# A change to a kernel

A Trainium2 kernel in raw Bass. Each change is traced through the code before it is run; then its result is given, and at the end why.

## The inputs

From the reference program:

~~~python
D_MODEL = 2048
BATCH = 1
SEQ = 256
DEPTH = 1
CHUNK = 64
Q_BLOCK = 128
HEAD_DIM = 128
D_MIX = D_MODEL
D_SB = D_MIX // 2
D_CH = D_MIX - D_SB
N_HEADS_SB = D_SB // HEAD_DIM
N_HEADS_CH = D_CH // HEAD_DIM
LEFT_CHUNKS = 8
BAND = LEFT_CHUNKS + 1
REL_CLIP = 256
N_REL = REL_CLIP + CHUNK
D_IN = 4 * D_SB + 4 * D_CH
NORM_EPS = 1e-6
NEG_BIG = -1e30
MLA_NOPE = 128
MLA_ROPE = 64
MLA_V = 128
MLA_HEADS = D_MODEL // MLA_V
MLA_Q_RANK = 768
MLA_KV_RANK = 512
MLA_QK = MLA_NOPE + MLA_ROPE
ROPE_THETA = 10000.0
SWA_HEAD_DIM = 64
SWA_HEADS = D_MODEL // SWA_HEAD_DIM
SWA_KV_HEADS = 4
SWA_GROUP = SWA_HEADS // SWA_KV_HEADS
WINDOW = 128
BLOCK = 128
REL_BUCKETS = 32
REL_MAX_DIST = 128
D_FF = 5632
CONV_WIDTH = 3
EPS = 1e-6
NEG = -1e30
MLA_IN = MLA_Q_RANK + MLA_KV_RANK + MLA_ROPE
SWA_Q = SWA_HEADS * SWA_HEAD_DIM
SWA_KV = SWA_KV_HEADS * SWA_HEAD_DIM
N_BRANCH = 2
IN_COLS = MLA_IN + SWA_Q + 2 * SWA_KV + N_BRANCH * D_MODEL
_drawn_inputs = setup_inputs
def setup_inputs(seed=0):
    out = dict(first_inputs(seed))
    for name, value in second_inputs(seed + 1).items():
        if name != "x":
            out[name + "_2"] = value
    return out
def setup_inputs(seed=0):
    import zlib
    import numpy as np
    out = dict(_drawn_inputs(seed))
    spreads = {}
    factors = {'norm_g': 6.122,
     'q_norm_g': 8.0,
     'k_norm_g': 8.0,
     'rel_bias': 8.0,
     'g_q_lat_2': 50.392,
     'g_kv_lat_2': 23.096,
     'sinks_2': 56.128,
     'conv_b_2': 200.0,
     'c_2': 3.509,
     'w_ada_2': 3.298,
     'b_ada_2': 8.0,
     'g_pre_mix_2': 8.0,
     'g_post_mix_2': 8.0,
     'w_in_2': 4.818,
     'w_uq_2': 5.144,
     'w_ukv_2': 4.839,
     'rel_bias_2': 44.38,
     'w_o_2': 4.82,
     'g_pre_ffn_2': 8.0,
     'g_post_ffn_2': 8.0,
     'w_up_2': 4.689,
     'conv_w_2': 4.679,
     'w_down_2': 4.686}
    for name, (base, spread) in spreads.items():
        noise = np.random.default_rng([zlib.crc32(name.encode()), seed]).standard_normal(out[name].shape)
        drawn = base * np.exp(spread * noise) if base else spread * noise
        out[name] = __import__('jax').numpy.asarray(drawn.astype(out[name].dtype))
    for name, factor in factors.items():
        out[name] = (out[name] * factor).astype(out[name].dtype)
    return out
~~~

## The kernel

This version passes the check below. Parts that the changes do not touch are left out, as marked.

~~~python
from contextlib import ExitStack, contextmanager
import numpy as np
import concourse.bass as bass
from concourse import mybir
F32 = mybir.dt.float32
F32R = mybir.dt.float32r
BF16 = mybir.dt.bfloat16
ALU = mybir.AluOpType
ACT = mybir.ActivationFunctionType
AX = mybir.AxisListType
ds = bass.ds
P = 128
SEQ = 256
ST = SEQ // P
D = 2048
KT = D // P
PANEL = 512
SLOTS = KT // 2
# ... lines 19 to 22 left out
HD = 128
# ... lines 24 to 27 left out
MLA_H, ROPE, Q_RANK, KV_RANK = 16, 64, 768, 512
QT, VT = Q_RANK // P, KV_RANK // P
# ... lines 30 to 37 left out
C_ADA, C_CONVB, C_CONVW = 128, 256, 384
PARAM_ROWS = [108, 96, FT * 2, FT * 2, FT * 2, FT * 2]
SH1, SC1, GT1, SH2, SC2, GT2 = range(6)
class Tally:
# ... lines 42 to 47 left out
        if self.i is not None and key in self.stride:
# ... lines 49 to 52 left out
    def ready(self, sem, k=1):
        return self._next(("ready", sem.name), k) + self.credits.get(sem.name, 0)
    def free(self, sem, k=1):
        return self._next(("free", sem.name), k)
    def skip(self, sem, k=1, what="ready"):
        self._next((what, sem.name), k)
# ... lines 59 to 64 left out
        before = dict(self.count)
# ... lines 66 to 74 left out
def block_kernel(nc, x, norm_g, w_in, q_norm_g, k_norm_g, rel_bias, w_out, c_2, w_ada_2, b_ada_2,
# ... lines 76 to 79 left out
    with ctx:
# ... lines 81 to 89 left out
        def sem(name):
            s = ctx.enter_context(nc.semaphore(name))
            semaphores[name] = s
            return s
# ... lines 94 to 97 left out
        aT_hi, aT_lo = aT[:, :, 0, :], aT[:, :, 1, :]
# ... lines 99 to 102 left out
        def rows(at, width):
            return arena[:, at:at + ST * width].rearrange("p (s n) -> p s n", s=ST)
        X = rows(0, D)
# ... lines 106 to 130 left out
        qkT = sb("qkT", [P, 2 * SEQ])
        s_sb = sb("s_sb", [P, 2, 384])
        pT = sb("pT", [P, 2, 384])
        bias = sb("bias", [P, 1024])
        cosT, sinT = [bias[:, 384 + SEQ * j:384 + SEQ * (j + 1)].rearrange("p (s n) -> p s n", s=ST) for j in range(2)]
        stage_r, tmp_r = stage[:, :, 0, :], stage[:, :, 1, :]
        krT = [qkT[:, SEQ * e:SEQ * (e + 1)] for e in range(2)]
        qrT = s_sb[:, 1, 0:SEQ]
        kv_inv = pT[:, 0, 0:SEQ]
# ... lines 140 to 145 left out
        ones = sb("ones", [P, P])
        col = sb("col", [P, 6 * P])
        mod = sb("mod", [P, 6, KT])
        silu_c = sb("silu_c", [P, KT])
        gains = sb("gains", [P, 4, KT])
# ... lines 151 to 162 left out
        PS = ctx.enter_context(nc.psum_tensor("PS", [P, 8, 512], F32))
        B_T, B_S0, B_S1, B_P, B_O = 2, 3, 4, 5, 7
        B_G = 6
        B_UP1 = 4
        B_Z = ((4, 3), (6, 5))
        table = qkT[0:BUCKETS + 1, 0:SWA_H]
        hot = pT[0:BUCKETS + 1, 0, 0:383]
        expanded = pT[0:SWA_H, 1, 0:383]
        conv_g = [s_sb[:, 0, 0:SEQ], pT[:, 0, 0:SEQ]]
        conv_u = [s_sb[:, 1, 0:SEQ], pT[:, 1, 0:SEQ]]
# ... lines 173 to 178 stand in the diff
        hi_ready, lo_ready = sem("hi_ready"), sem("lo_ready")
        chunk_used = sem("chunk_used")
        acc_ready = sem("acc_ready")
        acc_free = [sem("acc_free0"), sem("acc_free1")]
        gate_ready = sem("gate_ready")
        gates_used = sem("gates_used")
        ada_landed = [sem("ada_landed0"), sem("ada_landed1")]
# ... lines 186 to 198 left out
        act_step, dve_step, pool_step = sem("act_step"), sem("dve_step"), sem("pool_step")
        var_ready, std_ready = sem("var_ready"), sem("std_ready")
        x2_ready = sem("x2_ready")
        rows_ready = sem("rows_ready")
        rows_T = sem("rows_T")
        aT_hi_ready, aT_ready = sem("aT_hi_ready"), sem("aT_ready")
# ... lines 205 to 218 left out
        k_acc, k_out, v_acc, v_out = sem("k_acc"), sem("k_out"), sem("v_acc"), sem("v_out")
        kv_diag, kv_spread, kv_inv_ready = sem("kv_diag"), sem("kv_spread"), sem("kv_inv_ready")
        acc_zeroed, row_landed, ffn_row_landed = sem("acc_zeroed"), sem("row_landed"), sem("ffn_row_landed")
        spread_done, g_read, g_copied = sem("spread_done"), sem("g_read"), sem("g_copied")
        conv_b, conv_sum = sem("conv_b"), sem("conv_sum")
        conv_a, conv_d, conv_s, y_done = sem("conv_a"), sem("conv_d"), sem("conv_s"), sem("y_done")
        y_hi, y_ready = sem("y_hi"), sem("y_ready")
# ... lines 226 to 231 stand in the diff
        def part_of(buf, m, width):
            if width == PANEL:
                return buf[:, m % RING, :]
            if width == UQ:
                return buf[:, m % RING, 0:UQ]
            return buf[:, m % RING, :].rearrange("p (k n) -> p k n", k=2)[:, :, 0:width]
        def lat_width(m):
# ... lines 239 to 248 left out
        COLUMNS = ((0, 1), (2, 3), (4,), (5,), (6,), (7,), (), ())
# ... lines 250 to 255 left out
        N_PANELS = 16 + 4 + 3 + 1 + 4 + 4 + 4 + 4
        UQ, N_UQ, N_UKV = 4 * (HD + ROPE), 4 * QT, 4 * VT
        @block.sync
        def _(sp):
# ... lines 260 to 273 left out
            def load_chunk(w, j, c0, first=False, width=PANEL):
                load(w[2 * P * j:2 * P * (j + 1), ds(c0, width)].rearrange("(k p) n -> p k n", p=P), first)
# ... lines 276 to 280 left out
            def panel(w, c0, following, beside=None, width=PANEL):
                for slot in range(SLOTS):
                    if slot + RING < SLOTS:
                        load_chunk(w, slot + RING, c0, width=width)
# ... lines 285 to 300 left out
            for j, (a, b) in enumerate(X_PIECES):
                sp.dma_start(X[:, :, a:b], x[0, :, a:b].rearrange("(s p) n -> p s n", p=P)).then_inc(x_landed[j], 16)
# ... lines 303 to 309 left out
            def chunk_bias(h):
# ... lines 311 to 313 left out
                for q0 in (0, CHUNK):
                    first, end = 2 * P * b + CHUNK - q0, 2 * P * (b + 1)
                    src = bass.AP(rel_bias.tensor, h * N_REL, [[1, CHUNK], [1, end - first]])
                    sp.dma_start(bias[q0:q0 + CHUNK, first:end], src).then_inc(bias_landed[b], 16)
# ... lines 318 to 387 left out
            for k, (s, b) in enumerate(FINAL_ORDER):
# ... lines 389 to 393 left out
                sp.dma_start(out[0, s * P:(s + 1) * P, cols], X[:, s, cols]).then_inc(stored, 16)
            sp.wait_ge(stored, 16 * 4 * ST)
        @block.gpsimd
        def _(pool):
# ... lines 398 to 407 left out
            nc.gpsimd.memset(bias[:], NEG).then_inc(pool_step, 1)
# ... lines 409 to 436 left out
            pool.wait_ge(acc_free[1], credits["acc_free1"] + 9)
# ... lines 438 to 441 left out
            pool.wait_ge(rows_T, 8 + 8)
            for s in range(ST):
                nc.gpsimd.dma_start(X[:, s, :], x[0, s * P:(s + 1) * P, :]).then_inc(x_again, 16)
            pool.wait_ge(s_read, credits["s_read"] + N_B)
            nc.gpsimd.memset(bias[:, 0:384], 0.0).then_inc(pool_step, 1)
            pool.wait_ge(pool_step, 15)
            select(bias[:, 0:P], ALU.is_ge, 0, 1, -1, NEG).then_inc(mask_ready, 1)
            select(bias[:, 2 * P:3 * P], ALU.is_ge, 0, 1, -1, NEG).then_inc(mask_ready, 1)
            def rope(dst, src, heads, done):
# ... lines 451 to 457 left out
                nc.gpsimd.tensor_tensor(dst[:, :, 0:w], src, cosT[:, :, 0:w], ALU.mult).then_inc(pool_step, 1)
                pool.wait_ge(pool_step, T.ready(pool_step))
                nc.gpsimd.tensor_tensor(dst[:, :, 0:w], dst[:, :, 0:w], tmp_r[:, :, 0:w], ALU.add).then_inc(done, 1)
# ... lines 461 to 467 left out
            pool.wait_ge(rows_ready, 4)
            for s in range(ST):
                nc.gpsimd.dma_start(x1_dram[s * P:(s + 1) * P, :], X[:, s, :]).then_inc(x_saved, 16)
            pool.wait_ge(rope_landed, 64)
            pool.wait_ge(acc_free[1], credits["acc_free1"] + 16 + 4 + 3)
# ... lines 473 to 486 left out
            T.skip(qk_transposed, N_B, "free")
# ... lines 488 to 500 left out
            pool.wait_ge(acc_free[1], credits["acc_free1"] + 16 + 4 + 4 + 1)
            def window_bias(pair):
# ... lines 503 to 505 left out
                nc.gpsimd.dma_start(bias[:, 2 * BAND * b:2 * BAND * (b + 1)].rearrange("p (e n) -> p e n", e=2), src)\
                    .then_inc(win_landed[b], 16)
            stage_swa(0, 0)
            T.skip(bias_used, N_B, "free")
# ... lines 510 to 524 left out
            for s in range(ST):
                nc.gpsimd.dma_start(X[:, s, :], x1_dram[s * P:(s + 1) * P, :]).then_inc(x_again, 16)
            pool.wait_ge(rows_T, 8 + 8 + 8 + 5 + 8)
# ... lines 528 to 530 left out
            pool.wait_ge(rows_ready, 8)
            nc.gpsimd.dma_start(G_FFN, bass.AP(g_post_ffn_2.tensor, 0, [[0, P], [1, D]])).then_inc(ffn_row_landed, 16)
        @block.scalar
        def _(act):
            T = Tally(act, credits)
            n = [0]
            def split(width=PANEL):
                m = n[0]
                n[0] += 1
                act.wait_ge(landed[m % RING], T.ready(landed[m % RING], 16))
                act.wait_ge(chunk_used, T.free(chunk_used))
                nc.scalar.activation(part_of(w_hi, m, width), part_of(raw, m, width), ACT.Copy).then_inc(hi_ready, 1)
            for at, src in ((C_NORM, norm_g), (C_C, c_2)):
                act.dma_start(PARAM[at:at + KT, 0, :], src.rearrange("a (r n) -> (a r) n", n=P)).then_inc(norm_landed, 16)
            give(act, "qkT_full", "pT_full", "sb_qkT", "sb_w_done")
            nc.scalar.preload_act_table_set("natural_log_exp_and_others")
# ... lines 547 to 553 stand in the diff
                act.wait_ge(std_ready, T.ready(std_ready))
                r = stat[:, 8 + at:8 + at + n]
                nc.scalar.activation(r, stat[:, at:at + n], ACT.Ln).then_inc(act_step, 1)
                act.wait_ge(act_step, T.ready(act_step))
                nc.scalar.activation(r, r, ACT.Exp, scale=-0.5).then_inc(var_ready, 1)
            def columns_hi(j, dst, gain=None, shift=None, banks=B_T):
                act.wait_ge(rows_T, T.ready(rows_T))
                bank = PS[:, banks + j % 4, :]
                if gain is None:
                    last = nc.scalar.activation(dst[:, 2 * j:2 * j + 2, :], bank.rearrange("p (k t) -> p k t", k=2),
                                                ACT.Copy)
                else:
                    for k in range(2):
                        last = nc.scalar.activation(dst[:, 2 * j + k, :], bank[:, SEQ * k:SEQ * (k + 1)],
                                                    ACT.Identity, bias=shift(2 * j + k), scale=gain(2 * j + k))
                last.then_inc(aT_hi_ready, 1)
            def first_panel(*columns, out=None, **banks):
                for slot in range(SLOTS):
                    for j in COLUMNS[slot]:
                        columns_hi(j, *columns, **banks)
                    if out is not None and slot == SLOTS - 1:
                        out()
                    split()
            def after_T(kind, j=0):
                act.wait_ge(qk_transposed, T.ready(qk_transposed))
                act.wait_ge(scores_done, T.free(scores_done))
                if kind == "mla":
                    T.skip(scores_done, 1, "free")
                    nc.scalar.activation(qrT, PS[:, B_S1, 0:SEQ], ACT.Copy).then_inc(qkT_full, 1)
                    return
                if kind == "b":
                    nc.scalar.activation(qkT[:, 0:SEQ], PS[:, B_T, 0:SEQ], ACT.Copy, scale=col[:, C_QN:C_QN + 1])
                    last = nc.scalar.activation(qkT[:, SEQ:], PS[:, B_T, SEQ:], ACT.Copy, scale=col[:, C_KN:C_KN + 1])
                else:
                    w = SEQ if kind == "swa" and j else 2 * SEQ
                    last = nc.scalar.activation(qkT[:, 0:w], PS[:, B_T, 0:w], ACT.Copy)
                last.then_inc(qkT_full, 1)
            def after_S(kind, i=None, j=None):
# ... lines 592 to 596 left out
                for e in range(n):
                    if kind == "swa":
                        nc.scalar.activation(by_tile(12)[:, :, e], by_tile(4)[:, :, e], ACT.Exp,
                                             bias=sink[:, ds(i * 8 + (2 * j + e), 1)])
                    for t, (a, b) in enumerate(((0, P), (P, 384))):
                        last = nc.scalar.activation(s_sb[:, e, a:b], s_sb[:, e, a:b], ACT.Exp,
                                                    bias=smx[:, 4 + n * t + e:5 + n * t + e],
                                                    accum_out=smx[:, 8 + n * t + e:9 + n * t + e])
                last.then_inc(p_done, 1)
            def after_P(kind):
                act.wait_ge(p_transposed, T.ready(p_transposed))
                act.wait_ge(o_ready, T.free(o_ready))
                for e in range(2 if kind == "swa" else 1):
                    last = nc.scalar.activation(pT[:, e, :], PS[:, B_P + e, 0:384], ACT.Copy)
                last.then_inc(pT_full, 1)
            def squares_b(p):
                for s in range(ST):
                    act.wait_ge(acc_free[s], T.ready(acc_free[s]))
                    for j in range(PANEL // HD):
                        nc.scalar.activation(full[:, 0:HD], QKV_B[:, s, ds(p * PANEL + j * HD, HD)], ACT.Square,
                                             accum_out=mean_b[:, s, ds(p * (PANEL // HD) + j, 1)]).then_inc(act_step, 1)
                        act.wait_ge(act_step, T.ready(act_step))
            def sb_T():
                act.wait_ge(sb_transposed, T.ready(sb_transposed))
                act.wait_ge(sb_zdone, T.free(sb_zdone))
                nc.scalar.activation(qkT[:, 0:SEQ], PS[:, B_T, 0:SEQ], ACT.Copy, scale=float(HD ** -0.5))
                nc.scalar.activation(qkT[:, SEQ:], PS[:, B_T, SEQ:], ACT.Copy).then_inc(sb_qkT, 1)
            def sb_Z(b):
# ... lines 625 to 632 left out
                for e, w in ((0, SEQ), (1, P)):
                    last = nc.scalar.activation(s_sb[:, e, 0:w], s_sb[:, e, 0:w], ACT.Ln, bias=1.0)
                last.then_inc(sb_ln, 1)
            def sb_C(b):
# ... lines 637 to 639 left out
                nc.scalar.activation(pT[:, 1, 0:P], PS[:, B_Z[b][1], 0:P], ACT.Exp).then_inc(sb_w_done, 1)
# ... lines 641 to 647 left out
            def copy_out(dst, chunks=SLOTS, row_scale=None):
                for s in range(ST):
                    products(s, chunks)
                    d = dst(s)
                    nc.scalar.activation(d, PS[:, s, 0:d.shape[-1]], ACT.Copy,
                                         scale=row_scale(s) if row_scale else 1.0).then_inc(acc_free[s], 1)
            def gate(func, gates=GATES[1], row_scale=None):
# ... lines 655 to 657 left out
                for s in range(ST):
                    products(s)
                    nc.scalar.activation(gates[:, s, :], PS[:, s, :], func,
                                         scale=row_scale(s) if row_scale else 1.0).then_inc(acc_free[s], 1)
# ... lines 662 to 753 left out
            def x1_squares(p):
                for s in range(ST):
                    act.wait_ge(acc_free[s], T.ready(acc_free[s]))
# ... lines 757 to 775 left out
            for slot in range(SLOTS):
                if slot == SLOTS - 1:
                    for s in range(ST):
                        products(s)
                        nc.scalar.activation(KR[:, s, :], PS[:, s, LAT - 2 * PANEL - ROPE:LAT - 2 * PANEL], ACT.Copy)
                        nc.scalar.activation(LATR[:, s, 2 * PANEL:LAT], PS[:, s, 0:LAT - 2 * PANEL], ACT.Copy)\
                            .then_inc(acc_free[s], 1)
# ... lines 783 to 795 left out
            for g in range(4):
                for k in range(QT):
# ... lines 798 to 806 left out
                    if g == 0 and k < 4:
                        part, s = divmod(k, ST)
                        act.wait_ge(acc_free[s], 1 + 16 + 4 + 3)
# ... lines 810 to 833 left out
            T.skip(acc_ready, 4)
            T.skip(chunk_used, 4 * SLOTS)
# ... lines 836 to 849 left out
            first_panel(aT_hi, out=first_squares)
# ... lines 851 to 855 left out
            def x2_square(j):
                s, half = j // 2, j % 2
                act.wait_ge(x2_ready, j + 1)
                square(X[:, s, 1024 * half:1024 * (half + 1)], squares[:, 2 * s + half:2 * s + half + 1])
# ... lines 860 to 876 left out
            def cross(b, bank, parts=(0, 1)):
                if b == 0 and 1 in parts:
                    act.wait_ge(chunk_used, T.ready(chunk_used, SLOTS))
                for k in parts:
                    last = nc.scalar.activation(halves[b][k], PS[:, bank + 2 * k, SEQ:2 * SEQ], ACT.Copy)
                last.then_inc(conv_b, 1)
            def taps(pair, b, summed=None):
                act.wait_ge(conv_sum, summed or T.ready(conv_sum))
                act.wait_ge(y_done, T.free(y_done))
                for k, (dst, tile) in enumerate(((conv_g[b], pair), (conv_u[b], pair + FT))):
                    last = nc.scalar.activation(dst, halves[b][k], ACT.Identity,
                                                bias=col[:, ds(tile + C_CONVB, 1)],
# ... lines 889 to 893 left out
            def y_split(kt, slot):
                nc.scalar.activation(aT_hi[:, slot, :], YT[:, ds(kt, 1), :].rearrange("p a t -> p (a t)"),
                                     ACT.Copy).then_inc(y_hi, 1)
            def up_panel(before, odd, last=False):
                for slot in range(SLOTS):
# ... lines 899 to 901 left out
                    if slot < 2:
                        cross(slot, (0 if odd else B_UP1) + slot)
                    if slot in (4, 5):
                        silu(slot - 4)
                        if last:
                            y_split(slot - 4, slot - 4)
                    if last and slot == 6:
                        act.wait_ge(spread_done, 3)
                        nc.scalar.activation(ADA_GT2, PS[:, 0:4, :].rearrange("p b n -> p (b n)"), ACT.Copy)\
                            .then_inc(g_copied, 1)
# ... lines 912 to 918 stand in the diff
                up_panel(i * 4 + 2, False)
            up_panel(40, True, last=True)
            for b in range(2):
                cross(b, B_UP1 + b, (1,))
            split()
            for b in range(2):
                taps(42 + b, b, credits["conv_sum"] + FT + 2)
# ... lines 926 to 952 left out
            for k, (s, b) in enumerate(BY_PE):
                act.wait_ge(fin_sum, k + 1)
                nc.scalar.activation(X[:, s, PANEL * b:PANEL * (b + 1)], PS[:, 4 * s + b, :],
                                     ACT.Copy).then_inc(fin_act, 1)
        @block.vector
        def _(dve):
            T = Tally(dve, credits)
            n = [0]
            def split(width=PANEL):
                m = n[0]
                n[0] += 1
                dve.wait_ge(hi_ready, T.ready(hi_ready))
                nc.vector.tensor_tensor(part_of(w_lo, m, width), part_of(raw, m, width),
                                        part_of(w_hi, m, width).bitcast(F32), ALU.subtract).then_inc(lo_ready, 1)
            def link(ins):
                ins.then_inc(dve_step, 1)
                dve.wait_ge(dve_step, T.ready(dve_step))
# ... lines 970 to 976 left out
            def gated(s, squares=False):
                if squares:
                    dve.wait_ge(gate_ready, T.ready(gate_ready))
                else:
                    dve.wait_ge(acc_free[s], T.ready(acc_free[s]))
                if s == 0:
                    T.skip(acc_ready)
                else:
                    T.skip(chunk_used, SLOTS)
            def copy_out(dst, chunks=SLOTS):
                for s in range(ST):
                    products(s, chunks)
                    d = dst(s)
                    nc.vector.tensor_copy(d, PS[:, s, 0:d.shape[-1]]).then_inc(acc_free[s], 1)
            def scaled_out(dst):
                for s in range(ST):
                    products(s)
                    nc.vector.tensor_scalar(dst(s), PS[:, s, :], stat[:, 8 + s:9 + s], None, ALU.mult)\
                        .then_inc(acc_free[s], 1)
# ... lines 996 to 1001 left out
            def ada(acc, half, kt):
# ... lines 1003 to 1007 left out
                nc.vector.scalar_tensor_tensor(out=part, in0=ada_raw[:, j, :], scalar=silu_c[:, ds(kt, 1)],
                                               in1=part, op0=ALU.mult, op1=ALU.add).then_inc(ada_done, 1)
# ... lines 1010 to 1016 left out
            def mod_sums(part, bank):
# ... lines 1018 to 1021 left out
                nc.vector.tensor_tensor(mod[:, part, :], total, col[:, C_ADA + KT * part:C_ADA + KT * (part + 1)],
                                        ALU.add).then_inc(mod_ready, 1)
                T.skip(mod_ready)
            def gain(j, g, part):
                dve.wait_ge(mod_ready, T.ready(mod_ready, 0))
                nc.vector.scalar_tensor_tensor(out=gains[:, j, :], in0=mod[:, part, :], scalar=1.0,
                                               in1=col[:, g:g + KT], op0=ALU.add, op1=ALU.mult).then_inc(mod_ready, 1)
# ... lines 1029 to 1043 left out
            def row_mean(s, parts):
# ... lines 1045 to 1047 left out
                nc.vector.tensor_scalar(v, v, 1.0 / D, EPS, ALU.mult, ALU.add).then_inc(std_ready, 1)
# ... lines 1049 to 1051 left out
            def diagonals(at, n=ST):
# ... lines 1053 to 1055 left out
                last.then_inc(rows_ready, 2)
            def columns_lo(j, dst, hi, gain=None, shift=None, banks=B_T):
                dve.wait_ge(aT_hi_ready, T.ready(aT_hi_ready))
                bank = PS[:, banks + j % 4, :]
                if gain is not None and shift is None:
# ... lines 1061 to 1064 left out
                    last.then_inc(aT_ready, 1)
                    T.skip(aT_ready)
                    return
                if gain is not None:
                    dve.wait_ge(aT_ready, T.ready(aT_ready, 0))
# ... lines 1070 to 1073 left out
                    bank = full
                nc.vector.tensor_tensor(dst[:, 2 * j:2 * j + 2, :], bank.rearrange("p (k t) -> p k t", k=2),
                                        hi[:, 2 * j:2 * j + 2, :].bitcast(F32), ALU.subtract).then_inc(aT_ready, 1)
# ... lines 1077 to 1081 left out
            def first_panel(beside, *columns, out=None, **banks):
                for slot in range(SLOTS):
                    for j in COLUMNS[slot]:
                        columns_lo(j, *columns, **banks)
                    if out is not None and slot == SLOTS - 1:
                        out()
                    split()
                    beside(slot)
            def softmax(kind, scale, i=None, j=None):
# ... lines 1091 to 1119 left out
                if kind == "swa":
                    nc.vector.scalar_tensor_tensor(
                        out=smx[:, 4:8].rearrange("p (t e) -> p t e", t=ST), in0=top, scalar=-1.0,
                        in1=minus_sink[:, :, ds(i * 8 + 2 * j, 2)], op0=ALU.mult, op1=ALU.min).then_inc(nm_full, 1)
                else:
                    nc.vector.tensor_scalar(smx[:, 4:6], smx[:, 0:2], -1.0, None, ALU.mult).then_inc(nm_full, 1)
# ... lines 1126 to 1143 left out
            def stage_b(h):
# ... lines 1145 to 1147 left out
                nc.vector.tensor_tensor(stage[:], src, r, ALU.mult).then_inc(stage_full, 1)
# ... lines 1149 to 1214 left out
            nc.vector.tensor_copy(expanded, PS[0:SWA_H, B_S0, 0:383]).then_inc(win_ready, 1)
# ... lines 1216 to 1219 left out
            nc.vector.tensor_scalar(v, v, 1.0 / HD, EPS, ALU.mult, ALU.add).then_inc(mean_b_ready, 1)
# ... lines 1221 to 1269 left out
            nc.vector.nop().then_inc(rows_ready, 2)
            OUTP = dict(**DP, **ADA)
            dve.wait_ge(acc_zeroed, 2)
            def add_out(c0):
                dve.wait_ge(x_again, 32)
                for s in range(ST):
                    products(s)
                    nc.vector.tensor_tensor(X[:, s, ds(c0, PANEL)], X[:, s, ds(c0, PANEL)], PS[:, s, :],
                                            ALU.add).then_inc(acc_free[s], 1)
# ... lines 1279 to 1370 left out
            def gate_mla(p):
                for s in range(ST):
                    gated(s)
                    o = QO(s, p)
                    last = nc.vector.tensor_tensor(o, o, GATES[1][:, s, :].rearrange("p (h n) -> p h n", h=4), ALU.mult)
                last.then_inc(gates_used, 1)
            for s in range(ST):
                T.skip(acc_free[s], 4 + 4 + 4)
# ... lines 1379 to 1384 left out
            def gate_swa(p):
                for s in range(ST):
                    gated(s)
                    o = QS[:, s, ds(p * PANEL, PANEL)]
                    link(nc.vector.tensor_tensor(o, o, GATES[1][:, s, :], ALU.mult))
                    o = o.rearrange("p (h n) -> p h n", h=4)
                    last = nc.vector.tensor_tensor(o, o, QO(s, p), ALU.add)
# ... lines 1392 to 1402 left out
            nc.vector.nop().then_inc(rows_ready, 2)
            def o_slot(slot):
                ada_piece(ADA_SH2[1], 0, slot, 8)
                if slot in (3, 6):
# ... lines 1407 to 1410 left out
                    nc.vector.tensor_tensor(B_MIX[:, cols], PS[:, B_G:B_G + 2, :].rearrange("p b n -> p (b n)"),
                                            B_MIX[:, cols], ALU.add).then_inc(g_read, 1)
                    dve.wait_ge(g_read, half + 1)
                    link(nc.vector.tensor_tensor(G_MIX[:, cols], B_MIX[:, cols], G_MIX[:, cols], ALU.mult))
            def o_out(i, rows=range(ST)):
                cols = slice(PANEL * i, PANEL * (i + 1))
                for s in rows:
                    gated(s, squares=True)
                    nc.vector.tensor_tensor(MIX[:, s, cols], PS[:, 2 * (i % 2) + s, :], G_MIX[:, cols],
                                            ALU.mult).then_inc(acc_free[s], 1)
            dve.wait_ge(acc_zeroed, 5)
            first_panel(o_slot, aT_lo, aT_hi, out=lambda: o_out(0))
# ... lines 1423 to 1432 left out
            def residual(s):
                inverse_rms(s, 1)
                dve.wait_ge(acc_free[s], 1 + N_PANELS)
                for half in range(2):
                    cols = slice(1024 * half, 1024 * (half + 1))
                    nc.vector.scalar_tensor_tensor(out=X[:, s, cols], in0=MIX[:, s, cols], scalar=stat[:, 8 + s:9 + s],
                                                   in1=X[:, s, cols], op0=ALU.mult, op1=ALU.add).then_inc(x2_ready, 1)
            dve.wait_ge(x_again, 64)
            for s in range(ST):
                row_mean(s, 4)
                o_out(3, [s])
                residual(s)
            split()
            mod_columns(SH2)
# ... lines 1447 to 1452 stand in the diff
                for k in parts:
                    last = nc.vector.tensor_tensor(halves[b][k], PS[:, bank + 2 * k, 0:SEQ], halves[b][k], ALU.add)
                last.then_inc(conv_sum, 1)
            def taps(pair, b):
                dve.wait_ge(conv_a, T.ready(conv_a))
                for tap, shift in ((1, 1), (0, 2)):
                    for k, (dst, tile) in enumerate(((conv_g[b], pair), (conv_u[b], pair + FT))):
                        last = nc.vector.scalar_tensor_tensor(
                            out=dst[:, shift:SEQ], in0=halves[b][k][:, 0:SEQ - shift],
                            scalar=col[:, ds(tile + (C_CONVW + P * tap), 1)], in1=dst[:, shift:SEQ],
                            op0=ALU.mult, op1=ALU.add)
                    if tap:
                        link(last)
                last.then_inc(conv_d, 1)
            def product(pair, b):
                dve.wait_ge(conv_s, T.ready(conv_s))
                nc.vector.tensor_tensor(YT[:, ds(pair, 1), :].rearrange("p a t -> p (a t)"), conv_g[b], conv_u[b],
                                        ALU.mult).then_inc(y_done, 1)
            def y_split(kt, slot):
                dve.wait_ge(y_hi, T.ready(y_hi))
                nc.vector.tensor_tensor(aT_lo[:, slot, :], YT[:, ds(kt, 1), :].rearrange("p a t -> p (a t)"),
                                        aT_hi[:, slot, :].bitcast(F32), ALU.subtract).then_inc(y_ready, 1)
            def up_panel(before, odd, kt=None, last=False):
                for slot in range(SLOTS):
# ... lines 1477 to 1480 left out
                    if last and slot == 7:
                        for b in range(2):
                            sums(b, B_UP1 + b, (0,))
                    if slot in (1, 2):
                        sums(slot - 1, (0 if odd else B_UP1) + slot - 1)
                    if slot in (3, 4):
                        taps(before + (slot - 3), slot - 3)
                    if slot in (5, 6):
# ... lines 1489 to 1496 stand in the diff
                up_panel(i * 4, True, i * 2)
                up_panel(i * 4 + 2, False, i * 2 + 1)
            with T.loop(2, **UP) as i:
                up_panel(i * 4 + 32, True)
                up_panel(i * 4 + 34, False)
            up_panel(40, True, last=True)
            for b in range(2):
                sums(b, B_UP1 + b, (1,))
# ... lines 1505 to 1521 left out
            link(nc.vector.tensor_tensor(G_FFN, ADA_GT2, G_FFN, ALU.mult))
# ... lines 1523 to 1535 left out
            def gained(s, b):
                dve.wait_ge(bank_squared, 4 * s + b + 1)
                nc.vector.tensor_tensor(H_FFN[:, s, PANEL * b:PANEL * (b + 1)], PS[:, 4 * s + b, :],
                                        G_FFN[:, PANEL * b:PANEL * (b + 1)], ALU.mult).then_inc(h_ready, 1)
            def mean_square(s):
                dve.wait_ge(bank_squared, 4 * s + 4)
                v = stat[:, s:s + 1]
                link(nc.vector.tensor_reduce(v, squares[:, 4 * s:4 * s + 4], AX.X, ALU.add))
                nc.vector.tensor_scalar(v, v, 1.0 / D, EPS, ALU.mult, ALU.add).then_inc(std_ready, 1)
            def final(s, b):
                cols = slice(PANEL * b, PANEL * (b + 1))
                nc.vector.scalar_tensor_tensor(out=X[:, s, cols], in0=H_FFN[:, s, cols], scalar=stat[:, 8 + s:9 + s],
                                               in1=X[:, s, cols], op0=ALU.mult, op1=ALU.add).then_inc(fin_ready, 1)
# ... lines 1549 to 1561 left out
            nc.vector.tensor_scalar(diag[:, 1, :], ident[:], stat[:, 9:10], None, ALU.mult).then_inc(fin_diag, 1)
# ... lines 1563 to 1568 left out
        def _(pe):
# ... lines 1570 to 1573 left out
            def three(dst, a_hi, a_lo, w_h, w_l, first, last):
                passes = ((a_hi, w_h), (a_hi, w_l), (a_lo, w_h))
                for j, (l, r) in enumerate(passes):
                    mm = pe.matmul(dst, l, r, start=first and j == 0, stop=last and j == 2)
                return mm
            def chunk(slot, kts, a_hi=None, a_lo=None, width=PANEL, k0=0, bank=0, wait=True):
# ... lines 1580 to 1585 left out
                for s in range(ST):
                    if slot == 0 and wait:
                        pe.wait_ge(acc_free[s], T.free(acc_free[s]))
                    for k in range(2):
                        kt = 2 * slot + k
                        mm = three(PS[:, bank + s, 0:width], a_hi[:, k0 + kt, s * P:(s + 1) * P], a_lo[:, k0 + kt, s * P:(s + 1) * P],
                                   wh[:, k, 0:width], wl[:, k, 0:width], kt == 0, kt == kts - 1)
                    if slot == kts // 2 - 1 and s == 0:
                        mm.then_inc(acc_ready, 1)
                mm.then_inc(chunk_used, 1)
            def row_by_row(slots, bank):
                at = [(n[0] + j) % RING for j in range(len(slots))]
                n[0] += len(slots)
                for s in range(ST):
                    for slot, m in zip(slots, at):
# ... lines 1601 to 1604 left out
                        for k in range(2):
                            kt = 2 * slot + k
                            mm = three(PS[:, bank + s, :], aT_hi[:, kt, s * P:(s + 1) * P], aT_lo[:, kt, s * P:(s + 1) * P],
                                       wh[:, k, :], wl[:, k, :], False, kt == KT - 1)
                        if s == 1:
                            mm.then_inc(chunk_used, 1)
                        elif slot == SLOTS - 1:
                            mm.then_inc(acc_ready, 1)
            def keep_busy(n, bank):
                for _ in range(n):
                    pe.transpose(PS[:, bank, 0:P], ident[:], ident[:])
            def transpose_group(j, src, scale=None, banks=B_T):
                for k in range(2):
                    for s in range(ST):
                        dst = PS[:, banks + j % 4, SEQ * k + P * s:SEQ * k + P * (s + 1)]
                        if scale is None:
                            tr = pe.transpose(dst, src(s, 2 * j + k), ident[:])
                        else:
                            tr = pe.matmul(dst, src(s, 2 * j + k), diag[:, scale(2 * j + k) + s, :], start=True,
                                           stop=True)
                tr.then_inc(rows_T, 1)
            def first_panel(src, scale=None, banks=B_T, step=None):
                def plain(slot, columns):
                    columns(slot + 1)
                    chunk(slot, KT)
                step = step or plain
                pe.wait_ge(rows_ready, T.ready(rows_ready, 2))
                base = T.ready(aT_ready, 8) - 8
                for j in range(4):
                    transpose_group(j, src, scale, banks)
                for slot in range(SLOTS):
                    step(slot, lambda n: pe.wait_ge(aT_ready, base + n))
                    if slot < 4:
                        transpose_group(slot + 4, src, scale, banks)
            def spread(acc, bank, parts):
                for b, part in enumerate(parts):
                    mm = pe.matmul(PS[:, bank + b, :], ones[:], acc[:, PANEL * part:PANEL * (part + 1)], start=True,
                                   stop=True)
                mm.then_inc(spread_done, 1)
# ... lines 1644 to 1648 left out
            def ada_reduce(acc):
                for k in range(KT):
                    mm = pe.matmul(PS[:, B_O, k:k + 1], acc[:, P * k:P * (k + 1)], ones[:, 0:1], start=True, stop=True)
                mm.then_inc(ada_cols, 1)
# ... lines 1653 to 1664 left out
            def mla_S(i, j):
# ... lines 1666 to 1669 left out
                for t in range(ST):
# ... lines 1671 to 1673 left out
                    mm = pe.matmul(dst, qrT[:, P * t:P * (t + 1)], krT[j % 2][:, 0:P * (t + 1)], start=False, stop=True)
                mm.then_inc(scores_done, 1)
            def head_S(kind):
                pe.wait_ge(qkT_full, T.ready(qkT_full))
                pe.wait_ge(s_read, T.free(s_read))
                for e in range(2 if kind == "swa" else 1):
                    p0, p1 = (SWA_D * e, SWA_D * (e + 1)) if kind == "swa" else (0, P)
                    for t in range(ST):
                        dst = PS[:, B_S0 + e, P * t:P * t + P * (t + 1)]
                        mm = pe.matmul(dst, qkT[p0:p1, P * t:P * (t + 1)], qkT[p0:p1, SEQ:SEQ + P * (t + 1)],
                                       start=True, stop=True)
                mm.then_inc(scores_done, 1)
# ... lines 1686 to 1692 left out
            def head_O(kind, v, heads=1, w=HD):
                pe.wait_ge(pT_full, T.ready(pT_full))
                pe.wait_ge(o_done, T.free(o_done))
                for e in range(heads):
# ... lines 1697 to 1699 left out
                    mm = pe.matmul(dst, pT[:, e, 2 * P:3 * P], v(1), start=False, stop=True)
                mm.then_inc(o_ready, 1)
# ... lines 1702 to 1724 left out
            def sb_O(h):
# ... lines 1726 to 1730 left out
                pe.matmul(PS[:, B_O, HD:2 * HD], pT[:, 1, 0:P], v(1), start=False, stop=True).then_inc(sb_o_ready, 1)
# ... lines 1732 to 1739 left out
            base = T.ready(aT_ready, 8) - 8
# ... lines 1741 to 1744 left out
            for slot in range(SLOTS):
                pe.wait_ge(aT_ready, base + slot + 1)
# ... lines 1747 to 1755 left out
            pe.matmul(PS[0:SWA_H, B_S0, 0:383], table, hot, start=True, stop=True).then_inc(win_cols, 1)
# ... lines 1757 to 1805 left out
            pe.wait_ge(acc_free[0], 1 + 16)
            pe.wait_ge(acc_free[1], 1 + 16)
# ... lines 1808 to 1823 left out
            base = T.ready(aT_ready, 5) - 5
            for slot in range(SLOTS):
                chunk(slot, KT)
                if slot < 5:
                    if slot == 4:
                        pe.wait_ge(aT_ready, base + 1)
                    transpose_group(slot, lambda s, k: LATR[:, s, P * k:P * (k + 1)])
            pe.wait_ge(aT_ready, base + 5)
# ... lines 1832 to 1835 left out
            def columns_pair(bank, m, offsets, kt, first, last):
                for e, at in enumerate(offsets):
                    w_h, w_l = w_hi[:, m, at:at + HD], w_lo[:, m, at:at + HD]
                    for j, (l, r) in enumerate(((w_h, latT_hi), (w_h, latT_lo), (w_l, latT_hi))):
                        mm = pe.matmul(PS[:, bank, SEQ * e:SEQ * (e + 1)], l, r[:, kt, :], start=first and e == 0 and j == 0,
                                       stop=last and j == 2, skip_group_check=True)
                return mm
            def rows_of(dst, s, m, cols, kt, first, last):
# ... lines 1844 to 1846 left out
                for j, (l, r) in enumerate(((latT_hi, w_h), (latT_hi, w_l), (latT_lo, w_h))):
                    mm = pe.matmul(dst.rearrange("p (h n) -> p h n", h=4), l[:, kt, own], r, start=first and j == 0,
                                   stop=last and j == 2, skip_group_check=True)
                return mm
            for g in range(4):
                for kt in range(QT):
# ... lines 1853 to 1856 left out
                    for a in range(2):
                        if first:
                            pe.wait_ge(q_out, 3 * g + a - 2) if g else pe.wait_ge(acc_free[a], T.free(acc_free[a], 0) + 1)
                        mm = columns_pair(a, m, [(HD + ROPE) * (2 * a + e) for e in range(2)], kt, first, last)
                        if last:
                            mm.then_inc(q_acc, 1)
                    if first and g:
                        pe.wait_ge(q_out, 3 * g)
                    for s in range(ST):
                        mm = rows_of(PS[:, 2, SEQ * s:SEQ * (s + 1)], s, m, (HD + ROPE, HD), kt, first and s == 0, last)
                    mm.then_inc(chunk_used, 1)
# ... lines 1868 to 1871 left out
                    if (g, kt) == (1, 1):
                        pe.wait_ge(kv_diag, 1)
                        for s in range(ST):
                            mm = pe.matmul(PS[:, 3, P * s:P * (s + 1)], ones[:], diag[:, s, :], start=True, stop=True)
                        mm.then_inc(kv_spread, 1)
            pe.wait_ge(kv_inv_ready, 1)
            for g in range(4):
                for kt in range(VT):
# ... lines 1880 to 1883 left out
                    for a in range(2):
                        if first:
                            pe.wait_ge(k_out, 2 * g + a - 1) if g else pe.wait_ge(q_out, 10 + a)
                        mm = columns_pair(a, m, [2 * HD * (2 * a + e) for e in range(2)], QT + kt, first, last)
                        if last:
                            mm.then_inc(k_acc, 1)
                    for s in range(ST):
                        if first:
                            pe.wait_ge(v_out, 2 * g + s - 1) if g else pe.wait_ge(q_out, 12)
                        mm = rows_of(PS[:, 2 + s, :], s, m, (2 * HD, HD), QT + kt, first, last)
                        if last and s == 0:
                            mm.then_inc(v_acc, 1)
                    mm.then_inc(chunk_used, 1)
# ... lines 1897 to 1900 left out
            ada_transpose(ADA_SH2[0], B_UP1)
# ... lines 1902 to 1912 left out
            keep_busy(20, B_G)
            def o_step(slot, columns):
                columns(slot + 1)
                chunk(slot, KT)
                if slot in (2, 5):
# ... lines 1918 to 1921 left out
                    spread(ADA_GT1, B_G, (0, 1) if slot == 2 else (2, 3))
            first_panel(lambda s, k: QS[:, s, P * k:P * (k + 1)], step=o_step)
            for p in range(1, 3):
                for slot in range(SLOTS):
                    chunk(slot, KT, bank=2 * (p % 2), wait=p > 1)
            for slot in range(SLOTS - 3):
                chunk(slot, KT, bank=2)
# ... lines 1929 to 1931 left out
            def up_chunk(slot, odd, columns=None):
                m = n[0] % RING
                n[0] += 1
                pe.wait_ge(lo_ready, T.ready(lo_ready))
                wh = w_hi[:, m, :].rearrange("p (k n) -> p k n", k=4)
                wl = w_lo[:, m, :].rearrange("p (k n) -> p k n", k=4)
                bank = (B_UP1 if odd else 0) + 2 * (slot % 2)
                kt = 4 * (slot // 2)
                def wide(e, k):
                    pe.matmul(PS[:, bank + e, :], wh[:, k, P * e:P * (e + 1)], aT[:, kt + k, :, :], start=kt + k == 0,
                              stop=False)
                def narrow(e, k):
                    return pe.matmul(PS[:, bank + e, 0:SEQ], wl[:, k, P * e:P * (e + 1)], aT[:, kt + k, 0, :],
                                     start=False, stop=kt + k == KT - 1)
                if slot == 0:
                    T.free(conv_sum)
                    pe.wait_ge(conv_sum, T.free(conv_sum))
                for k in range(4):
                    if columns is not None and k % 2 == 0:
                        columns(2 * (slot // 2) + k // 2 + 1)
                    for e in range(2):
                        wide(e, k)
# ... lines 1954 to 1964 stand in the diff
                        up_chunk(slot, odd)
            for slot in range(SLOTS):
                up_chunk(slot, True)
                if slot == 4:
                    pe.wait_ge(ada_done, credits["ada_done"] + 64 + 96 + 32)
                    pe.wait_ge(conv_sum, credits["conv_sum"] + FT - 2)
                    spread(ADA_GT2, 0, range(4))
            def down(j, at, s, half, first, last, used=False):
                for c in range(2):
                    cols = slice(PANEL * c, PANEL * (c + 1))
                    mm = three(PS[:, 4 * s + 2 * half + c, :], aT_hi[:, j, s * P:(s + 1) * P],
                               aT_lo[:, j, s * P:(s + 1) * P], w_hi[:, at, cols], w_lo[:, at, cols], first, last)
                    if last:
                        mm.then_inc(down_done, 1)
                if used:
                    mm.then_inc(chunk_used, 1)
# ... lines 1981 to 2013 left out
            for b in (2, 3):
                pe.wait_ge(h_ready, 4 + b + 1)
                pe.matmul(PS[:, 4 + b, :], ident[:], X[:, 1, PANEL * b:PANEL * (b + 1)], start=True, stop=False)
            pe.wait_ge(fin_diag, 1)
            for b in (2, 3):
                pe.matmul(PS[:, 4 + b, :], diag[:, 1, :], H_FFN[:, 1, PANEL * b:PANEL * (b + 1)], start=False,
# ... lines 2020 to 2056 left out
~~~

## The check

Each version is built for the chip and then run in the instruction-level simulator with its race detector on. The run must end, and the outputs must be finite and agree with the reference within bounds. A version can fail by a data race, a semaphore race, a deadlock, NaN or inf, wrong values, a read of memory that it has not written, or a refusal by the build. The simulator fills memory that was never written with NaN and refuses most reads of bytes that still belong to an earlier tile.

## Change 1, to the kernel above

~~~diff
--- before.py
+++ after.py
@@ -173,6 +173,9 @@
         halves = [[bias[:, 2 * SEQ * b + SEQ * k:2 * SEQ * b + SEQ * (k + 1)] for k in range(2)] for b in range(2)]
         diag = stage[:, :, :, :].rearrange("p a b n -> p (a b) n")
         full = s_sb[:, :, :].rearrange("p a b -> p (a b)")[:, 0:512]
+        scaled = [full, qkT[:, :]]
+        r_row = pT[:, 0, 0:SEQ]
+        B_R = 2
         x1_dram = nc.dram_tensor("x1_rows", (SEQ, D), F32, kind="Internal").ap()
         win_dram = nc.dram_tensor("window_bias", (SWA_H, TOEP), F32, kind="Internal").ap()
         landed = [sem(f"landed{i}") for i in range(RING)]
@@ -226,6 +229,7 @@
         down_done, bank_squared, h_ready, fin_ready = (
             sem("down_done"), sem("bank_squared"), sem("h_ready"), sem("fin_ready"))
         fin_diag, fin_sum, fin_act = sem("fin_diag"), sem("fin_sum"), sem("fin_act")
+        r_spread, col_scaled = sem("r_spread"), sem("col_scaled")
         def give(eng, *names):
             for name in names:
                 eng.nop().then_inc(semaphores[name], credits[name])
@@ -547,7 +551,7 @@
             def square(src, total):
                 width = src.shape[-1]
                 dst = s_sb[:, :, :].rearrange("p a b -> p (a b)")[:, 0:width] if width <= Q_RANK else \
-                    PS[:, B_S1:B_S1 + 2, :].rearrange("p b n -> p (b n)")[:, 0:width]
+                    PS[:, 0:2, :].rearrange("p b n -> p (b n)")[:, 0:width]
                 nc.scalar.activation(dst, src, ACT.Square, accum_out=total).then_inc(act_step, 1)
                 act.wait_ge(act_step, T.ready(act_step))
             def root(at, n=ST):
@@ -912,7 +916,15 @@
                     if last and slot == 7:
                         for b in range(2):
                             cross(b, B_UP1 + b, (0,))
-            first_panel(aT_hi, lambda k: gains[:, 1, k:k + 1], lambda k: mod[:, SH2, k:k + 1], banks=B_UP1)
+            for slot in range(SLOTS):
+                for j in COLUMNS[slot]:
+                    act.wait_ge(col_scaled, j + 1)
+                    for k in range(2):
+                        last = nc.scalar.activation(aT_hi[:, 2 * j + k, :], scaled[j % 2][:, SEQ * k:SEQ * (k + 1)],
+                                                    ACT.Identity, bias=mod[:, SH2, 2 * j + k:2 * j + k + 1])
+                    last.then_inc(aT_hi_ready, 1)
+                split()
+            T.skip(rows_T, 8)
             with T.loop(10, **{k: 4 * v for k, v in LANDED.items()}, free_chunk_used=16,
                         ready_chunk_used=16, ready_conv_sum=4, free_y_done=4, ready_conv_d=4) as i:
                 up_panel(i * 4, True)
@@ -1447,6 +1459,29 @@
             mean(2, [D], 2)
             inverse_rms(2)
             diagonals(2)
+            def scaled_columns(j):
+                dve.wait_ge(rows_T, 8 + 8 + 8 + 5 + 8 + j + 1)
+                if j > 1:
+                    dve.wait_ge(aT_ready, T.ready(aT_ready, 0))
+                bank = PS[:, B_UP1 + j % 4, :]
+                for k in range(2):
+                    last = nc.vector.scalar_tensor_tensor(
+                        out=scaled[j % 2][:, SEQ * k:SEQ * (k + 1)], in0=bank[:, SEQ * k:SEQ * (k + 1)],
+                        scalar=gains[:, 1, 2 * j + k:2 * j + k + 1], in1=r_row, op0=ALU.mult, op1=ALU.mult)
+                last.then_inc(col_scaled, 1)
+            def shifted_lo(j):
+                dve.wait_ge(aT_hi_ready, T.ready(aT_hi_ready))
+                for k in range(2):
+                    last = nc.vector.scalar_tensor_tensor(
+                        out=aT_lo[:, 2 * j + k, :], in0=scaled[j % 2][:, SEQ * k:SEQ * (k + 1)],
+                        scalar=mod[:, SH2, 2 * j + k:2 * j + k + 1], in1=aT_hi[:, 2 * j + k, :].bitcast(F32),
+                        op0=ALU.add, op1=ALU.subtract)
+                last.then_inc(aT_ready, 1)
+                T.skip(aT_ready)
+            dve.wait_ge(r_spread, 1)
+            link(nc.vector.tensor_copy(r_row, PS[:, B_R, 0:SEQ]))
+            scaled_columns(0)
+            scaled_columns(1)
             split()
             def sums(b, bank, parts=(0, 1)):
                 dve.wait_ge(conv_b, T.ready(conv_b))
@@ -1489,8 +1524,12 @@
                         product(before + (slot - 5), slot - 5)
                     if slot in (0, 7) and kt is not None:
                         ada(ADA_GT2, slot // 7, kt)
-            first_panel(lambda slot: None, aT_lo, aT_hi, lambda k: gains[:, 1, k:k + 1], lambda k: mod[:, SH2, k:k + 1],
-                        banks=B_UP1)
+            for slot in range(SLOTS):
+                for j in COLUMNS[slot]:
+                    shifted_lo(j)
+                    if j + 2 < 8:
+                        scaled_columns(j + 2)
+                split()
             dve.wait_ge(ffn_row_landed, 32)
             UP = dict(ready_hi_ready=16, ready_conv_b=4, ready_conv_a=4, ready_dve_step=4, ready_conv_s=4)
             with T.loop(8, **UP, ready_ada_landed0=32, ready_ada_landed1=32, ready_ada_done=4) as i:
@@ -1954,11 +1993,24 @@
                     for e in range(2):
                         mm = narrow(e, k)
                 mm.then_inc(chunk_used, 1)
-            keep_busy(38, B_G)
-            pe.wait_ge(acc_free[0], 1 + N_PANELS)
-            pe.wait_ge(acc_free[1], 1 + N_PANELS)
-            first_panel(lambda s, k: X[:, s, P * k:P * (k + 1)], lambda k: 0, B_UP1,
-                        lambda slot, columns: up_chunk(slot, False, columns))
+            def x2_columns(j):
+                transpose_group(j, lambda s, k: X[:, s, P * k:P * (k + 1)], None, B_UP1)
+            keep_busy(16, B_G)
+            pe.wait_ge(x2_ready, 4)
+            for j in range(3):
+                x2_columns(j)
+            keep_busy(8, B_S0)
+            pe.wait_ge(rows_ready, T.ready(rows_ready, 2))
+            for s in range(ST):
+                mm = pe.matmul(PS[:, B_R, P * s:P * (s + 1)], ones[:], diag[:, s, :], start=True, stop=True)
+            mm.then_inc(r_spread, 1)
+            x2_columns(3)
+            keep_busy(10, B_S0)
+            base = T.ready(aT_ready, 8) - 8
+            for slot in range(SLOTS):
+                up_chunk(slot, False, lambda n: pe.wait_ge(aT_ready, base + n))
+                if slot < 4:
+                    x2_columns(slot + 4)
             with T.loop(10, ready_lo_ready=16, free_conv_sum=4) as i:
                 for odd in (True, False):
                     for slot in range(SLOTS):
~~~

### Trace

**1. Hunks in order.**
- Names: `scaled = [full, qkT]`, `r_row = pT[:,0,0:256]`, `B_R = 2`.
- Semaphores: `r_spread`, `col_scaled`.
- `square` wider than 768: scratch moves from banks 4,5 to 0,1.
- ACT FFN first panel: waits `col_scaled`, reads `scaled`, adds bias, writes `aT_hi`; `T.skip(rows_T, 8)`.
- DVE: `scaled_columns`, `shifted_lo`, copy of bank 2 into `r_row`; its panel loop is rewritten.
- PE: plain transposes into banks 4..7, three of them before `rows_ready`; `ones` x `diag` into bank 2; filler in banks 6 and 3; the two `acc_free` waits go.

**2. Arithmetic.** Before, each transpose was a matmul against `diag`, giving x·r, then gain and shift. Now the transpose is plain. `ones` against `diag[:, s, :]` gives out[m,n] = r[n], a row over tokens, the same on every partition. Then (x·gain)·r lands in `scaled`. ACT adds `mod[:, SH2]`. DVE forms (scaled + shift) − hi. `SEQ*k + P*s` matches the column layout of `r_row`. The values are the same up to rounding.

**3. Operand rules.** `scaled_columns` has one PSUM input (in0), with `r_row` and the gain column in SBUF. The Trainium skill's PSUM page allows VectorE one PSUM tensor input, so this is legal. `shifted_lo` is all SBUF. All tiles start at partition 0. The outputs to `full`, `qkT` and `pT` are 256 columns per operation, and 512 fit `full` and `qkT`.

**4. Are the banks free for the early transposes?** `x2_columns(0..2)` write banks 4,5,6 after `pe.wait_ge(x2_ready, 4)`. `residual` increments twice per s, so 4 means both rows of X are final. That covers the removed `acc_free` waits, since `residual` itself waits `acc_free[s]` at `1 + N_PANELS` and DVE runs it after `o_out(3, [s])`. ACT's squares of x2 run at this very time and formerly wrote banks 4,5. They now write 0,1, which avoids a collision. Bank 6 already held 38 unguarded filler transposes here; now it holds 16, before `x2_columns(2)` on the same engine.
`mod_columns(SH2)` on DVE follows `residual` and may still read PSUM. The printed `ada_reduce` writes `B_O` = 7. Group 3, the one for bank 7, comes only after the wait on `rows_ready`, which `diagonals(2)` raises later on DVE. The body of `mod_columns` and the PE lines just before are left out, so bank 7 is likely but not shown for SH2.

**5. Banks 0,1 for squares.** The o panel 2 used banks 0,1. `o_out(2)` read them before `o_out(3)`, and `x2_ready` comes after that. Panel 3 sits in banks 2,3. `up_chunk(0, False)` writes banks 0,1 only after `aT_ready`, which follows `scaled`, `r_spread`, `rows_ready`, the inverse root and so the squares. For x2 this is ordered. Any other callers wider than 768 would be in left-out lines; the latents (768, 512) and panels of 512 go to `s_sb`.

**6. Banks 2 and 3.** Filler `keep_busy(8, B_S0)` writes bank 3 after `x2_ready` 4. The last reader, `o_out(3, [1])`, is earlier on DVE, and ACT's part precedes `gate_ready`. The r matmuls write bank 2 after `rows_ready`. `up_chunk(1)` overwrites bank 2 after `aT_ready` base+1, which follows the `link` on the copy.

**7. Counts of `rows_T`.** DVE waits 8+8+8+5+8+j+1, that is 38 for j=0 and 45 for j=7. Pool waits for 37 before reusing an area after the o panel, so 37 groups precede. Each `x2_columns` raises it by one. ACT's tally accounts for eight with `T.skip(rows_T, 8)`, and PE raises eight. `col_scaled` reaches 8 and ACT waits 1..8.

**8. Reuse of `scaled`.** `scaled_columns(2)` overwrites `full` after `shifted_lo(0)`, which waited for ACT's hi, so ACT's read is finished. DVE's own read closes with `dve.wait_ge(aT_ready, T.ready(aT_ready, 0))` after `T.skip(aT_ready)`. For j=7, `scaled_columns(7)` follows `shifted_lo(5)`: the same buffer, closed the same way.

**9. PSUM reuse by transposes 4..7.** `up_chunk(0)` calls columns(1) and (2), then group 4 rewrites bank 4: group 0 was consumed at `aT_ready` base+1. Slot 1 again reaches base+2, then group 5 into bank 5. Slot 2 reaches base+4, then group 6; slot 3, then group 7. All are covered.

**10. Does the look-ahead deadlock?** DVE's order is scaled 0, scaled 1, split, then slot 0: lo0, scaled2, lo1, scaled3, split. `scaled_columns(3)` needs group 3, which PE issues unconditionally after the r matmuls. Slot 1: lo2, scaled4 (needs `up_chunk(0)`), lo3, scaled5 (needs `up_chunk(1)`). Both chunks need base+2, already raised, and two `lo_ready`. The split after the `residual` loop and the one after `scaled_columns(1)` come after every o chunk was consumed; they supply chunks 1 and 2, and chunk 0 is supplied by an earlier split. Slot 2's scaled6 needs chunk 2 and base+4: four splits are done by then. Slot 3's scaled7 needs chunk 3: five done. ACT's split in slot 0 waits only `col_scaled` 2, raised before DVE's own split; in slot 1 it waits 4, raised before DVE's slot-0 split. No cycle appears.

**11. Overwritten SBUF.** `full` shares `s_sb` with ACT's 512-wide squares. Those precede the root and `rows_ready`, so DVE's write is later. `qkT` and `pT[:,0]` were last read by attention matmuls, which PE finished before `r_spread`. Later `conv_g`, `conv_u` reuse `s_sb` and `pT`. ACT's `taps` wait on `conv_sum`, which follows `cross`, `chunk_used` and the full set of `aT_ready`. Is `aT_hi` overwritten while PE reads it for o? `col_scaled` follows `rows_T` 38, and PE matmuls complete in order, so the o matmuls are done.

**12. Same-engine reads.** The Vector page says DRAIN does not make read-after-write safe. `r_row` is closed by `link`. `gains` and `mod` are closed through `rows_ready` and `r_spread`, a round trip after those writes. `scaled` is read back only after `aT_hi_ready`.

**13. Weighing.** No printed line fails. The riskiest accesses are transposes 0..2 into banks 4..6 ahead of `rows_ready`. `x2_ready` and the moved square scratch close the visible part; the bank of `mod_columns(SH2)` and any wide squares elsewhere stay unseen. If it fails, a data race on PSUM is likeliest. The forecast is a pass.

Verdict before the run: it passes the check (chance of passing: 77 in 100).

### Result

The version passed the check. It also gave the right result on a Trainium2 chip.

## Why change 1 passed

A near version failed with a data race:

~~~text
PsumBankConflict: PSUM bank conflict (core 0): PE WRITE(PS) and the earlier Activation WRITE(PS) both use PSUM bank 0, partitions 0-31, and nothing orders them: the earlier instruction is Activation instruction #891 and engine PE is only synchronized with Activation instructions through #888.
Prior Instruction I-4049 : ACT Activation wait:S[x2_ready]>=4 out=[dt.float32@PS_set:[[4096, 128], [1, 1024]], dt.float32@squares_set+3:[[8, 128], [1, 1]]] in=[dt.float32@arena_set+3072:[[19584, 128], [1, 1024]], 0, 1, 0] func=ActivationFunctionType.Square  update:S[act_step]++1
[cut]
~~~

From that version to this one:

~~~diff
--- before.py
+++ after.py
@@ -2000,5 +2000,5 @@
             for j in range(3):
                 x2_columns(j)
-            keep_busy(8, 0)
+            keep_busy(8, B_S0)
             pe.wait_ge(rows_ready, T.ready(rows_ready, 2))
             for s in range(ST):
@@ -2006,5 +2006,5 @@
             mm.then_inc(r_spread, 1)
             x2_columns(3)
-            keep_busy(10, 0)
+            keep_busy(10, B_S0)
             base = T.ready(aT_ready, 8) - 8
             for slot in range(SLOTS):
~~~

The delicate stretch is the PE work released by `pe.wait_ge(x2_ready, 4)`. ACT's last x2 square starts on that same value (`act.wait_ge(x2_ready, j + 1)`, j = 3), and its 1024-wide scratch is now `PS[:, 0:2, :]`, banks 0 and 1. Until `pe.wait_ge(rows_ready, ...)`, nothing orders PE behind that square. The passing PE code therefore writes only bank 6 (`keep_busy(16, B_G)`, which stands just before the `x2_ready` wait), banks 4 to 6 (`x2_columns(0..2)`) and bank 3 (`keep_busy(8, B_S0)`). Bank 3 was last read by `o_out(3, [1])`, ahead of `residual(1)` on DVE.

The near version had `keep_busy(8, 0)` at this place. Its message shows just this: a PE write and Activation #891, the Square waiting on `x2_ready` >= 4 with total `squares_set+3`, both in bank 0, and PE synchronized only through #888. The message names no PE instruction; the pair is likely one of those eight transposes, since the ten later ones stand after the `rows_ready` wait, which follows the mean over the squares. The rule is in the message and in the Trainium skill's PSUM page: two engines may not touch one bank and quadrant unordered.

The first PE write to bank 0 is now `up_chunk(0)`, behind `aT_ready`.

The trace in hindsight. The forecast was right. Steps 4 to 6 decided it: squares in banks 0 and 1, early PE writes in banks 3 to 6, and `up_chunk` in bank 0 only after `aT_ready`. Step 6 checked bank 3 against DVE's reader but did not say that bank 0 or 1 would race there.

Step 10 is false in "waits only `col_scaled` 2": besides that, ACT's `split` waits on `landed[m % RING]` and `chunk_used`, and `RING` is not printed. The run settles that no deadlock follows.

It also settles the doubts over `mod_columns(SH2)` and bank 7 (step 4) and other wide squares (step 5). Those, ACT's part before `gate_ready` (step 6) and the last readers of `qkT` and `pT` (step 11) rested on left-out lines.

To carry over. When filler or early PE writes move ahead of a wait, list every PSUM bank that another engine still uses as scratch at that moment, results nobody reads included, and check that the filler's bank is not among them.
